# A change to a kernel

A Trainium2 kernel in raw Bass. Each change is traced through the code before it is run; then its result is given, and at the end why.

## The inputs

From the reference program:

~~~python
D_MODEL = 1024
BATCH = 1
SEQ = 256
DEPTH = 2
CHUNK = 64
D_MIX = D_MODEL
D_LRU = D_MIX // 2
LRU_BLOCKS = 8
LRU_BLOCK = D_LRU // LRU_BLOCKS
CONV_WIDTH = 4
LRU_C = 8.0
D_ATTN = D_MIX - D_LRU
HEAD_DIM = 64
N_Q_HEADS = D_ATTN // HEAD_DIM
N_KV_HEADS = 2
Q_PER_KV = N_Q_HEADS // N_KV_HEADS
D_KV = N_KV_HEADS * HEAD_DIM
WINDOW = 128
WINDOW_CHUNKS = WINDOW // CHUNK
BAND = WINDOW_CHUNKS * CHUNK
ROT_DIM = HEAD_DIM // 4
ROPE_THETA = 500000.0
MASK_VALUE = -1e30
OFF_GATE = D_LRU
OFF_Q = 2 * D_LRU
OFF_K = OFF_Q + D_ATTN
OFF_V = OFF_K + D_KV
D_IN = OFF_V + D_KV
D_FF = 2816
N_EXPERTS = 8
TOP_K = 2
D_FF_EXPERT = 2816
MOE_BLOCK = 256
N_DENSE = (DEPTH + 1) // 2
N_MOE = DEPTH // 2
DEEPNORM_ALPHA = (2 * DEPTH) ** 0.25
DEEPNORM_BETA = (8 * DEPTH) ** -0.25
LN_EPS = 1e-5
kernel_name = 'hybrid_rglru_swa_moe_deepnorm'
F32 = jnp.float32
~~~

The reference program's inputs, by name, type and shape:

~~~text
x: float32 [1, 256, 1024]
ln1_g: float32 [2, 1024]
ln1_b: float32 [2, 1024]
w_in: float32 [2, 1024, 1792]
conv_w: float32 [2, 4, 512]
conv_b: float32 [2, 512]
lru_wa: float32 [2, 8, 64, 64]
lru_ba: float32 [2, 512]
lru_wx: float32 [2, 8, 64, 64]
lru_bx: float32 [2, 512]
lru_lambda: float32 [2, 512]
attn_sink: float32 [2, 8]
w_out: float32 [2, 1024, 1024]
ln2_g: float32 [2, 1024]
ln2_b: float32 [2, 1024]
ffn_w_gate: float32 [1, 1024, 2816]
ffn_w_up: float32 [1, 1024, 2816]
ffn_w_down: float32 [1, 2816, 1024]
router_w: float32 [1, 1024, 8]
router_b: float32 [1, 8]
exp_w_gate: float32 [1, 8, 1024, 2816]
exp_w_up: float32 [1, 8, 1024, 2816]
exp_w_down: float32 [1, 8, 2816, 1024]
~~~

## The kernel

This version passes the check below. Parts that the changes do not touch are left out, as marked.

~~~python
from contextlib import ExitStack
import numpy as np
import concourse.bass as bass
from concourse import mybir
F32 = mybir.dt.float32
F32R = mybir.dt.float32r
I32 = mybir.dt.int32
U32 = mybir.dt.uint32
ALU = mybir.AluOpType
ACT = mybir.ActivationFunctionType
AX = mybir.AxisListType.X
P = 128
T = 256
NT = T // P
D = 1024
# ... lines 16 to 27 left out
NCH = F // FC
NE = 8
ALPHA = float((2 * DEPTH) ** 0.25)
# ... lines 31 to 33 left out
RING = 11
# ... lines 35 to 41 left out
FFP = 3 * NCH
# ... lines 43 to 63 left out
NARROW = 64
CLASSES = "WNWNWNWN"
NJ = len(CLASSES)
EXTRA = 8
# ... lines 68 to 73 left out
NTAB = NJ + EXTRA + 1
def piece_of(m):
    J, i = divmod(m, FFP)
# ... lines 77 to 94 left out
class Steps:
    def __init__(self, eng, sem):
        self.eng, self.sem, self.base, self.k = eng, sem, 0, 0
# ... lines 98 to 100 left out
    def mark(self, ins):
        self.k += 1
        ins.then_inc(self.sem, 1)
    def settle(self):
        self.eng.wait_ge(self.sem, self.base + self.k)
def build(nc, W, x_d, par_d, wbd_d, gb_d, cst_d, rt_d, out_d):
    with ExitStack() as ctx:
        def sb(name, shape, dt=F32):
            return ctx.enter_context(nc.sbuf_tensor(name, shape, dt))
        def sem(name):
            return ctx.enter_context(nc.semaphore(name))
# ... lines 112 to 131 left out
        bnst = sb("bnst", [P, NT, 2, 6])
        mv = sb("mv", [P, NT, 2])
        rstd = sb("rstd", [P, NT])
        eps = sb("eps", [P, 1])
# ... lines 136 to 142 left out
        S = sb("S", [P, NT, P])
        ST = sb("ST", [P, NT, P], F32R)
        he = sb("he", [P, FC])
        yh = sb("yh", [P, D], F32R)
        yl = sb("yl", [P, D], F32R)
# ... lines 148 to 151 left out
        acc = sb("acc", [P, NT, D])
# ... lines 153 to 160 left out
        def region(first, n, pat=None, **kw):
            r = scr[:, first:first + n]
# ... lines 163 to 187 left out
        def small(first, n, pat=None, **kw):
            r = msc[:, first:first + n]
            return r.rearrange(pat, **kw) if pat else r
        lg = small(0, 16, "p (t e) -> p t e", t=NT)
        mx8 = small(16, 16, "p (t e) -> p t e", t=NT)
        ix8 = small(32, 16, "p (t e) -> p t e", t=NT)
        ixf = small(48, 16, "p (t e) -> p t e", t=NT)
        oh = small(64, 32, "p (a t e) -> p a t e", a=2, t=NT)
        mk = small(96, 16, "p (t e) -> p t e", t=NT)
        tw = small(112, 8, "p (a t) -> p a t", a=4)
        wt_e = small(120, 16, "p (t e) -> p t e", t=NT)
        ps_e = small(136, 16, "p (t e) -> p t e", t=NT)
        wt = small(152, 2 * (NTAB + 1), "p (t e) -> p t e", t=NT)
        ps_ = small(188, 2 * NTAB, "p (t e) -> p t e", t=NT)
# ... lines 202 to 207 stand in the diff
        def grid(first):
            return tabs[:, first:first + NTAB * NE].rearrange("p (j e) -> p j e", j=NTAB)
        key, rank, small_e, job, cap = (tab(NE * i) for i in range(5))
        more1, more2, more, at1, at2 = (tab(NE * i) for i in range(5, 10))
        off, part, ej = (tab(80 + 20 * i, NTAB) for i in range(3))
# ... lines 213 to 217 left out
        dump = raw[RING - 1][:, D:2 * D]
        y32 = raw[RING - 1][:, 0:512]
        bank = ctx.enter_context(nc.psum_tensor("bank", [P, 8, 512], F32))
# ... lines 221 to 277 left out
        xTb_rdy = sem("xTb_rdy")
        yh_sb = sem("yh_sb")
        acc0_rdy = sem("acc0_rdy")
        p_rdy = sem("p_rdy")
        pt_ps = sem("pt_ps")
# ... lines 283 to 289 stand in the diff
        xb_rdy = sem("xb_rdy")
        var_rdy = sem("var_rdy")
        std_rdy = sem("std_rdy")
        gu0_ps = sem("gu0_ps")
        silu_rdy = sem("silu_rdy")
        h_rdy = sem("h_rdy")
# ... lines 296 to 305 left out
        cnt_rdy = sem("cnt_rdy")
        cnt_ps = sem("cnt_ps")
        pool_step = sem("pool_step")
        freed = sem("narrow_piece_freed")
        xr_sb = sem("xr_sb")
# ... lines 311 to 318 stand in the diff
        xgl_rdy = sem("xgl_rdy")
        st_ps = sem("st_ps")
        st_sb = sem("st_sb")
        yl_sb = sem("yl_sb")
        sc_ps = sem("sc_ps")
        acc_rdy = sem("acc_rdy")
        dve_step = sem("dve_step")
        dve_tail = sem("dve_tail")
        out_done = sem("out_done")
        block = ctx.enter_context(nc.Block())
        SB = (0, 1, 7, 6)
        LB = (6, 7, 0, 1)
        def xbank(t, g):
            return 6 * t + g
        @block.sync
        def _(sp):
            sp.dma_start(x[:, 0, :], x_d[0]).then_inc(x_in[0], 16)
            sp.dma_start(raw[0][:, 0:HW], W[0][:, 0:HW]).then_inc(first_half, 16)
            sp.dma_start(raw[0][:, HW:PW], W[0][:, HW:PW]).then_inc(raw_in[0], 16)
            sp.dma_start(x[:, 1, :], x_d[1]).then_inc(x_in[1], 16)
# ... lines 339 to 341 left out
            with sp.Fori(1, rounds) as r:
                for s in range(RING):
                    sp.wait_ge(used, r * (2 * RING) + 2 * (s + 1 - RING))
                    sp.dma_start(raw[s][:, :], W[bass.ds(r * RING + s, 1)].rearrange("a p n -> (a p) n")
                                 ).then_inc(raw_in[s], 16)
            for m in range(NJ * FFP):
# ... lines 348 to 354 left out
                elif m >= SLOTS:
# ... lines 356 to 358 left out
                    else:
                        sp.wait_ge(freed, n * FFP + i + 1)
# ... lines 361 to 368 left out
                sp.dma_start(piece_slot(s), W[bass.ds(base + (STREAM + i), 1)].rearrange("a p n -> (a p) n")
                             ).then_inc(raw_in[s], 16)
            sp.wait_ge(tab_rdy, 2)
            extra = sp.value_load(extra_i[0:1, 0:1], min_val=0, max_val=EXTRA)
            with sp.If(extra > 0):
                with sp.Fori(0, extra) as x_:
                    base = sp.value_load(jobs_i[0:1, bass.ds(x_ + NJ, 1)], min_val=0, max_val=(NE - 1) * FFP)
                    for i in range(FFP):
                        s = i % RING
                        held = i - RING + FFP
                        if i < RING:
                            held = max(held, max(range(SEQ.index(s), NJ * FFP, SLOTS)) - (NJ - 1) * FFP)
                        sp.wait_ge(freed, x_ * FFP + (held + 1 + FFP * (NJ // 2 - 1)))
                        sp.dma_start(raw[s][:, :], W[bass.ds(base + (STREAM + i), 1)].rearrange("a p n -> (a p) n")
                                     ).then_inc(raw_in[s], 16)
            for n in range(2):
                sp.wait_ge(x_rdy, 2 * (2 * DEPTH - 1) * NT + n + 1)
                sp.dma_start(out_d[1][:, n * 512:(n + 1) * 512],
                             acc[:, 1, n * 512:(n + 1) * 512]).then_inc(out_done, 16)
            sp.wait_ge(out_done, 16 * 2 * NT)
        @block.gpsimd
        def _(pool):
# ... lines 391 to 393 left out
            def low(p):
                for h in range(2):
                    pool.wait_ge(hi_rdy, 2 * p + h + 1)
                    nc.gpsimd.tensor_tensor(low_of(p)[:, h * HW:(h + 1) * HW], piece_slot(place(p)[0])[:, h * HW:(h + 1) * HW],
                                            whi[:, p % SPLIT, h * HW:(h + 1) * HW].bitcast(F32),
                                            ALU.subtract).then_inc(pool_lo, 1)
            def job_tables():
# ... lines 401 to 432 left out
                G.tensor_copy(jobs_i[:, 0:NJ], ej[:, 0:NJ]).then_inc(order_rdy, 1)
# ... lines 434 to 470 left out
                G.tensor_tensor(ps_, ps_, off.unsqueeze(1).broadcast_to([P, NT, NTAB]), ALU.add).then_inc(tab_rdy, 1)
                link(G.tensor_tensor(prod, in0, rows(key), ALU.mult))
                total(ej, prod, prod)
                G.tensor_copy(jobs_i[:, NJ:], ej[:, NJ:]).then_inc(tab_rdy, 1)
                by_token(wt[:, :, 1:NTAB + 1], wt_e).then_inc(tab_rdy, 1)
            for l in range(DEPTH):
# ... lines 477 to 490 left out
                else:
                    job_tables()
                    pool.wait_ge(freed, LAST_SPARE + (NJ // 2 - 1) * FFP + 1)
# ... lines 494 to 500 left out
        def _(pe):
# ... lines 502 to 692 left out
            def downmm(slot, wlow, k, parts, st, en, t, ns=(0, 1)):
# ... lines 694 to 696 left out
                for n in ns:
                    nc.tensor.matmul(bank[:, 2 + 2 * t + n, :], sh, wh[:, n * 512:(n + 1) * 512], start=st, stop=False,
                                     skip_group_check=True)
# ... lines 700 to 717 left out
            def dense():
# ... lines 719 to 732 left out
                def turn_h(c):
                    pe.wait_ge(h_rdy, NT * (c + 1))
# ... lines 735 to 744 left out
                for i, (kind, c) in enumerate(FFORDER[:T_MID]):
                    if i < 2:
                        continue
                    for t in range(NT):
# ... lines 749 to 756 left out
                        else:
                            if kind == "A":
                                pe.wait_ge(h_rdy, NT * (c - 1) + t + 1)
# ... lines 760 to 770 left out
                def turn_last(t):
                    pe.wait_ge(h_rdy, NT * (NCH - 1) + t + 1)
# ... lines 773 to 788 left out
            def gather(b, m):
                for k in range(4):
                    kk = 4 * b + k
                    for t in range(NT):
                        last = nc.tensor.matmul(bank[:, 4 + b, k * P:k * P + m], x[:, t, kk * P:(kk + 1) * P],
                                                S[:, t, 0:m], start=(t == 0), stop=(t == NT - 1))
                last.then_inc(xg_ps, 1)
            def gather_rows():
                for t in range(NT):
                    for n in range(2):
                        last = nc.tensor.matmul(bank[n * NARROW:(n + 1) * NARROW, 4, :], S[:, t, 0:NARROW],
                                                x[:, t, n * 512:(n + 1) * 512], start=t == 0, stop=t == NT - 1,
                                                skip_group_check=True)
# ... lines 802 to 807 left out
            def scatter_wide(t, n, b):
                nc.tensor.matmul(bank[:, b, :], ST[:, t, :], yh[:, n * 512:(n + 1) * 512], start=True, stop=False)
                nc.tensor.matmul(bank[:, b, :], ST[:, t, :], yl[:, n * 512:(n + 1) * 512], start=False,
                                 stop=True).then_inc(sc_ps, 1)
            def scatter_narrow(t):
                for n in range(2):
                    r = slice(n * NARROW, (n + 1) * NARROW)
                    nc.tensor.matmul(bank[:, 4 + n, :], ST[r, t, :], yh[r, 0:512], start=True, stop=False,
                                     skip_group_check=True)
                for n in range(2):
                    r = slice(n * NARROW, (n + 1) * NARROW)
                    nc.tensor.matmul(bank[:, 4 + n, :], ST[r, t, :], yl[r, 0:512], start=False, stop=True,
                                     skip_group_check=True).then_inc(sc_ps, 1)
            def narrow_piece(kind, c, slot, h):
                w = piece_slot(slot)
                for k in (2 * h, 2 * h + 1):
                    if kind == "D":
                        n = k % 2
                        last = nc.tensor.matmul(bank[n * NARROW:(n + 1) * NARROW, 2, :],
                                                hT[:, c % 2, h * NARROW:(h + 1) * NARROW],
                                                w[:, h * D + n * 512:h * D + (n + 1) * 512],
                                                start=c == 0 and h == 0, stop=c == NCH - 1 and h == 1,
                                                skip_group_check=True)
                        continue
                    kk = 4 * "AB".index(kind) + k
                    gu = w[:, k * 512:(k + 1) * 512].rearrange("p (a n) -> p a n", a=2)
                    for n in range(2):
                        last = nc.tensor.matmul(
                            bank[n * NARROW:(n + 1) * NARROW, c % 2, 0:FC].rearrange("p (a n) -> p a n", a=2),
# ... lines 837 to 843 stand in the diff
                        pe.wait_ge(yl_sb, J)
                        pe.wait_ge(st_sb, J)
                    else:
                        pe.wait_ge(acc_rdy, J * 4 - 2)
                    if wide_before:
                        scatter_wide(t, 0, 4)
                        scatter_wide(t, 1, 5)
# ... lines 851 to 856 stand in the diff
                        else:
                            for n in range(2):
                                last = nc.tensor.matmul(bank[n * NARROW:(n + 1) * NARROW, 7, t * P:(t + 1) * P],
# ... lines 860 to 866 stand in the diff
                    if wide_after:
                        gather(halves[i], WIDE)
                    elif halves[i] == 0:
                        gather_rows()
                    else:
                        turn_rows(J // 2 + 1)
            def wide_job(J, n, first):
                def turn_h(c):
                    pe.wait_ge(h_rdy, NT * NCH + J * NCH + c + 1)
                    transpose_h(lambda t, k: he[:, k * P:(k + 1) * P], 1)
                for i, (kind, c) in enumerate(FFORDER):
                    slot = (STREAM + n * FFP + i) % SPLIT
                    wl = low_slot(home(J, i)[0])
                    for h in range(2):
                        pe.wait_ge(lo_rdy, 2 * (STREAM + n * FFP + i) + h + 1)
                        if kind == "D":
                            if h == 0:
                                if c == 0:
                                    if first:
                                        pe.wait_ge(cnt_rdy, 1)
                                    else:
                                        pe.wait_ge(yl_sb, J)
# ... lines 889 to 893 left out
                                pe.wait_ge(xgl_rdy, 2 * n + "AB".index(kind) + 1)
                            for k in (2 * h, 2 * h + 1):
                                last = gate_up(slot, wl, "AB".index(kind), k, xgh, xgl, 0, c % 2)
                        last.then_inc(used, 1)
                        if i == T_MID and h == 0:
# ... lines 899 to 906 stand in the diff
                    gather_rows()
                    turn_rows(n + 1)
                def turn_h(c):
                    pe.wait_ge(h_rdy, J * NCH + (NT * NCH + c + 1))
                    for n in range(2):
                        last = nc.tensor.matmul(bank[n * NARROW:(n + 1) * NARROW, 6, 0:P],
                                                he[:, n * NARROW:(n + 1) * NARROW], ident[:], start=True, stop=True)
                    last.then_inc(hT_ps, 1)
                for i, (kind, c) in enumerate(FFORDER):
                    slot, there = home(J, i)
                    pe.wait_ge(raw_in[slot], there)
                    for h in range(2):
                        if kind == "D" and h == 0:
                            if c == 0:
                                pe.wait_ge(yl_sb, J)
                            pe.wait_ge(hT_sb, n * NCH + (c + 1))
                        if kind != "D" and c == 0 and h == 0:
                            pe.wait_ge(xg_sb, n + 1)
                        last = narrow_piece(kind, c, slot, h)
                        if h:
                            last.then_inc(freed, 1)
                        if i == T_MID and h == 0:
# ... lines 929 to 935 stand in the diff
                        if t == 1 and g == 1:
                            pe.wait_ge(xTb_rdy, 1)
                        else:
                            pe.wait_ge(xTa_rdy, 2 * t + g + 1)
# ... lines 940 to 966 left out
            gather(1, WIDE)
            for J in range(NJ):
                if J == NJ - 2:
                    extra = pe.value_load(extra_i[0:1, 0:1], min_val=0, max_val=EXTRA)
# ... lines 971 to 990 stand in the diff
            act.dma_start(ident[:], cst_d[:, 0:P]).then_inc(ident_in, 16)
            def hi_half(p, h):
                if p == 0 and h == 0:
                    act.wait_ge(first_half, 16)
# ... lines 995 to 998 left out
                nc.scalar.activation(whi[:, p % SPLIT, h * HW:(h + 1) * HW], piece_slot(place(p)[0])[:, h * HW:(h + 1) * HW],
                                     ACT.Copy).then_inc(hi_rdy, 1)
# ... lines 1001 to 1003 left out
            def split_x(ph, t, groups=(0, 1)):
                for g in groups:
                    act.wait_ge(xT_ps, 4 * ph + 2 * t + g + 1)
                    nc.scalar.activation(xTh[:, 4 * g:4 * g + 4, t * P:(t + 1) * P],
                                         bank[:, xbank(t, g), :].rearrange("p (k t) -> p k t", k=4),
                                         ACT.Copy).then_inc(xTh_rdy, 1)
            def std(ph, then_hi):
                for t in range(NT):
# ... lines 1012 to 1014 left out
                    nc.scalar.activation(rstd[:, t:t + 1], mv[:, t, 1:2], ACT.Sqrt, bias=eps[:, 0:1]).then_inc(std_rdy, 1)
# ... lines 1016 to 1019 left out
                    if ph == 2:
                        for g in range(2 - t):
                            act.wait_ge(xT_ps, 12 + 2 * t + g + 1)
                            nc.scalar.activation(xT[:, 4 * g:4 * g + 4, t * P:(t + 1) * P],
                                                 bank[:, xbank(t, g), :].rearrange("p (k t) -> p k t", k=4),
                                                 ACT.Copy).then_inc(xTa_rdy, 1)
            def mixer(l):
                p0 = l * (MIXP + FFP)
                if l == 0:
# ... lines 1029 to 1035 left out
                    nc.scalar.activation(nsp[:, 2], nsp[:, 1], ACT.Exp, scale=-1.0).then_inc(nsp_e, 1)
                hi(p0 + 2)
                def rows_out(j, b, o):
                    act.wait_ge(used, 2 * (p0 + j + 1))
                    nc.scalar.activation(qkv[:, :, o * 256:(o + 1) * 256],
                                         bank[:, b, :].rearrange("p (t n) -> p t n", t=NT),
                                         ACT.Copy).then_inc(qkv_sb, 1)
                    hi(p0 + j + 3)
                def sigmoids(cp):
                    for g in range(2):
                        b = cp if g == 0 else 7 - cp
                        act.wait_ge(gate_ps, 4 * l + 2 * cp + g + 1)
                        for c in range(2):
                            o = TAPS * CT + (1 + g) * CT + 2 * cp + c
                            last = nc.scalar.activation(ri[:, g, 2 * cp + c, :], bank[:, b, c * T:(c + 1) * T],
                                                        ACT.Sigmoid, bias=par[:, l, o:o + 1])
# ... lines 1052 to 1054 left out
                for t in range(NT):
                    nc.scalar.activation(qkv[:, t, 0:512], bank[:, 2 + t, :], ACT.Copy).then_inc(qkv_sb, 1)
                hi(p0 + 4)
                for j in range(2):
                    act.wait_ge(used, 2 * (p0 + j + 3))
                    nc.scalar.activation(up[:, 2 * j:2 * j + 2, TAPS:TAPS + T],
                                         bank[:, j, :].rearrange("p (c t) -> p c t", c=2), ACT.Copy).then_inc(u_sb, 1)
# ... lines 1062 to 1067 left out
                for g in range(2):
                    for c in (2 * g, 2 * g + 1):
                        nc.scalar.activation(avec[:, c, :], ri[:, 0, c, :], ACT.Exp, scale=nsp[:, 0, l, c:c + 1])
                    for c in (2 * g, 2 * g + 1):
                        last = nc.scalar.activation(tmp[:, c, :], ri[:, 0, c, :], ACT.Tanh,
                                                    scale=nsp[:, 1, l, c:c + 1])
# ... lines 1074 to 1080 left out
                for g in range(2):
                    act.wait_ge(v_rdy, 2 * l + g + 1)
                    nc.scalar.activation(ri[:, 0, 2 * g:2 * g + 2], tmp[:, 2 * g:2 * g + 2], ACT.Sqrt).then_inc(sq_rdy, 1)
                gelu(0)
                for b in range(2):
                    act.wait_ge(qT_ps, 3 * l + b + 1)
                    nc.scalar.activation(qT[:, 2 * b:2 * b + 2, :], bank[:, 3 + b, :].rearrange("p (r t) -> p r t", r=2),
                                         ACT.Copy).then_inc(qT_sb, 1)
                act.wait_ge(qT_ps, 3 * l + 3)
                nc.scalar.activation(kT[:, :, CH:CH + T], bank[:, 2, :].rearrange("p (g t) -> p g t", g=NKV),
                                     ACT.Copy).then_inc(qT_sb, 1)
# ... lines 1092 to 1094 left out
                nc.scalar.activation(xTh[:, 2:4, :], tmp[:, 2:4, :], ACT.Copy).then_inc(yh_rdy, 1)
                hi(p0 + 8)
                for b in range(4):
                    act.wait_ge(s_max, 5 * l + b + 1)
                    for r in range(4):
                        n = 4 * b + r
                        last = nc.scalar.activation(pr[:, b, r, :], bank[:, SB[b], r * P:(r + 1) * P], ACT.Exp,
                                                    bias=sm[:, 1, n:n + 1], scale=0.125, accum_out=sm[:, 2, n:n + 1])
# ... lines 1103 to 1107 left out
                for b in range(2):
                    act.wait_ge(pt_ps, 4 * l + b + 1)
                    nc.scalar.activation(pt[:, b], bank[:, SB[b], :].rearrange("p (r q) -> p r q", r=4),
                                         ACT.Copy).then_inc(pt_sb, 1)
                for g in range(2):
                    act.wait_ge(o_ps, 2 * l + g + 1)
                    nc.scalar.activation(xTh[:, 4 + 2 * g:6 + 2 * g, :],
                                         bank[:, g, :].rearrange("p (r t) -> p r t", r=2), ACT.Copy).then_inc(yh_rdy, 1)
                    hi_half(p0 + 10, g)
                hi(p0 + 11)
                nc.scalar.activation(junk[:, 2 * l:2 * l + 1], ident[:, 0:1], ACT.Sqrt)
                hi_half(p0 + 12, 0)
                std(2 * l, p0 + 12)
            def dense():
                def high_h(c):
                    act.wait_ge(hT_ps, c + 1)
                    nc.scalar.activation(hbuf[c % 2][0], bank[:, 6:8, 0:FC], ACT.Copy).then_inc(hTh_rdy, 1)
                def high_last(t):
# ... lines 1126 to 1129 left out
                    nc.scalar.activation(hbuf[(NCH - 1) % 2][0][:, t, :], bank[:, 6 + t, 0:FC],
                                         ACT.Copy).then_inc(hTh_rdy if t else hTh0_rdy, 1)
                nc.scalar.activation(junk[:, 4:5], ident[:, 0:1], ACT.Silu)
                for i in range(FFP):
# ... lines 1134 to 1148 left out
                    if i < NT:
                        act.wait_ge(x_rdy, 2 * (i + 1))
                        for n in range(2):
                            nc.scalar.activation(bank[:, 2 + 2 * i + n, :], x[:, i, n * 512:(n + 1) * 512], ACT.Copy,
                                                 scale=ALPHA).then_inc(seed_rdy, 1)
# ... lines 1154 to 1160 left out
                    if i == T_MID:
                        nc.scalar.activation(junk[:, 1:2], ident[:, 0:1], ACT.Sqrt)
# ... lines 1163 to 1169 left out
            for t in range(NT):
                nc.scalar.activation(acc[:, t, :], x[:, t, :], ACT.Copy, scale=ALPHA).then_inc(acc0_rdy, 1)
            def rows_wide(J, n):
                for b in range(2):
                    act.wait_ge(xg_ps, 2 * J + b + 1)
                    nc.scalar.activation(xgh[:, 4 * b:4 * b + 4], bank[:, 4 + b, :].rearrange("p (k s) -> p k s", k=4),
                                         ACT.Copy).then_inc(xgh_rdy, 1)
            def rows_out(J):
                act.wait_ge(tab_rdy, 3)
                act.wait_ge(xg_ps, 2 * J + 1)
                nc.scalar.activation(xr, bank[:, 4, :], ACT.Copy).then_inc(xr_sb, 1)
            def rows_narrow(J):
                act.wait_ge(xg_ps, 2 * J + 2)
                nc.scalar.activation(xg[:].rearrange("p (n j) s -> p n j s", n=2),
                                     bank[:, 5, :].rearrange("p (j n s) -> p n j s", j=4, n=2),
                                     ACT.Copy).then_inc(xg_sb, 1)
            def expert_split(J, n, i, h):
                q = STREAM + n * FFP + i
                if h == 0:
                    act.wait_ge(raw_in[home(J, i)[0]], home(J, i)[1])
# ... lines 1190 to 1197 stand in the diff
                if wide_before:
                    nc.scalar.activation(yh[:], bank[:, 2:4, :].rearrange("p b n -> p (b n)"), ACT.Copy).then_inc(yh_sb, 1)
                else:
                    nc.scalar.activation(yh[:, 0:512], bank[:, 2, :], ACT.Copy).then_inc(yh_sb, 1)
            def wide_job(J, n, first):
                def high_h(c):
                    act.wait_ge(hT_ps, NCH + J * NCH + c + 1)
                    nc.scalar.activation(hth[:, c % 2, :], bank[:, 6, 0:FC], ACT.Copy).then_inc(hTh_rdy, 1)
# ... lines 1206 to 1209 left out
                for i in range(FFP):
                    if i == 0 and not first:
                        act.wait_ge(freed, n * FFP)
# ... lines 1213 to 1217 left out
                    if i == ST_AT:
                        copy_ST(J)
                    if i == (FIRST_XR_AT if first else XR_AT):
# ... lines 1221 to 1230 left out
            def narrow_job(J, n, wide_before, next_wide):
                if not wide_before:
                    rows_out(J)
                    rows_narrow(J)
                def turned(c):
                    act.wait_ge(hT_ps, J * NCH + (NCH + c + 1))
                    nc.scalar.activation(hT[:, c % 2, 0:P], bank[:, 6, 0:P], ACT.Copy).then_inc(hT_sb, 1)
                def silu(c):
                    act.wait_ge(freed, n * FFP + (STEP[("B", c)] + 1))
                    nc.scalar.activation(he[:, 0:P], bank[:, c % 2, 0:P], ACT.Silu).then_inc(silu_rdy, 1)
                for i in range(FFP):
                    if i == 0:
                        if wide_before:
                            act.wait_ge(used, 2 * (STREAM + (n + 1) * FFP))
                        else:
                            act.wait_ge(freed, n * FFP)
                        y_high(J, wide_before)
                    if i in H_AT:
                        silu(H_AT[i])
# ... lines 1250 to 1256 stand in the diff
                        rows_wide(J + 1, n + 1)
                if next_wide:
                    for i in range(2):
                        for h in range(2):
                            expert_split(J + 1, n + 1, i, h)
            rows_wide(0, 0)
            nc.scalar.activation(junk[:, 5:6], ident[:, 0:1], ACT.Silu)
            for J in range(NJ):
                if CLASSES[J] == "W":
                    wide_job(J, J // 2, J == 0)
                else:
                    narrow_job(J, J // 2, True, J < NJ - 1)
            extra = act.value_load(extra_i[0:1, 0:1], min_val=0, max_val=EXTRA)
# ... lines 1270 to 1285 stand in the diff
                nc.scalar.activation(acc[:, 0, n * 512:(n + 1) * 512], bank[:, LB[n], :], ACT.Copy,
                                     scale=rstd[:, 0:1]).then_inc(xs_rdy, 1)
            for n in range(2):
                act.wait_ge(xb_rdy, n + 1)
                act.dma_start(out_d[0][:, n * 512:(n + 1) * 512], acc[:, 0, n * 512:(n + 1) * 512]).then_inc(out_done, 16)
        @block.vector
        def _(dve):
            chain = Steps(dve, dve_step)
            link = chain.link
            V = nc.vector
            def lo_half(p, h):
# ... lines 1297 to 1300 left out
                V.tensor_tensor(low_of(p)[:, h * HW:(h + 1) * HW], piece_slot(place(p)[0])[:, h * HW:(h + 1) * HW],
                                whi[:, p % SPLIT, h * HW:(h + 1) * HW].bitcast(F32),
                                ALU.subtract).then_inc(lo_rdy, 3 if after_pool else 1)
# ... lines 1304 to 1306 left out
            def split_x(ph, t, groups=(0, 1)):
                for g in groups:
                    dve.wait_ge(xTh_rdy, 4 * ph + 2 * t + g + 1)
                    V.tensor_tensor(xTl[:, 4 * g:4 * g + 4, t * P:(t + 1) * P],
                                    bank[:, xbank(t, g), :].rearrange("p (k t) -> p k t", k=4),
                                    xTh[:, 4 * g:4 * g + 4, t * P:(t + 1) * P].bitcast(F32),
                                    ALU.subtract).then_inc(xTl_rdy, 1)
# ... lines 1314 to 1317 left out
            def halves(t):
                return [(bank[:, 2 + 2 * t + n, :], slice(n * 512, (n + 1) * 512)) for n in range(2)]
            def residual(t):
                for y, at in halves(t):
                    V.scalar_tensor_tensor(y, x[:, t, at], ALPHA, y, ALU.mult, ALU.add).then_inc(res_rdy, 1)
            def norm(ph, last_piece):
                def sums(t):
# ... lines 1325 to 1328 left out
                    for n, (y, at) in enumerate(halves(t)):
                        chain.mark(V.bn_stats(bnst[:, t, n, :], y))
                def stats(t):
                    chain.settle()
                    V.bn_aggr(mv[:, t, :], bnst[:, t].rearrange("p a b -> p (a b)")).then_inc(var_rdy, 1)
                def scale(t):
                    dve.wait_ge(var_rdy, NT * ph + t + 1)
                    dve.wait_ge(gb_in, 16 * (ph + 1))
                    for y, at in halves(t):
                        chain.mark(V.scalar_tensor_tensor(y, y, mv[:, t, 0:1], gb[:, 0, at], ALU.subtract, ALU.mult))
                    dve.wait_ge(std_rdy, NT * ph + t + 1)
                    link(V.reciprocal(rstd[:, t:t + 1], rstd[:, t:t + 1]))
                    for y, at in halves(t):
                        V.scalar_tensor_tensor(x[:, t, at], y, rstd[:, t:t + 1], gb[:, 1, at],
# ... lines 1343 to 1345 left out
                scale(0)
# ... lines 1347 to 1352 left out
                scale(1)
# ... lines 1354 to 1377 left out
            def mixer(l):
                p0 = l * (MIXP + FFP)
                pl = par[:, l, :]
                if l == 0:
                    V.memset(htl[:, :, :].bitcast(F32), 0.0).then_inc(warm_rdy, 1)
                    V.memset(eps[:], EPS).then_inc(eps_rdy, 1)
# ... lines 1384 to 1387 left out
                dve.wait_ge(dve_step, chain.base + chain.k)
# ... lines 1389 to 1403 left out
                for j in range(2):
                    dve.wait_ge(u_sb, 2 * l + j + 1)
                    for tap in range(TAPS):
                        for c in (2 * j, 2 * j + 1):
                            w = pl[:, tap * CT + c:tap * CT + c + 1]
                            src = up[:, c, 1 + tap:1 + tap + T]
                            if tap == 0:
                                V.tensor_scalar(uc[:, c, :], src, w, pl[:, TAPS * CT + c:TAPS * CT + c + 1],
                                                ALU.mult, ALU.add).then_inc(chain.sem, 1)
                                chain.k += 1
                            else:
                                dve.wait_ge(chain.sem, chain.base + chain.k - 1)
                                ins = V.scalar_tensor_tensor(uc[:, c, :], src, w, uc[:, c, :], ALU.mult, ALU.add)
                                if tap == TAPS - 1:
                                    ins.then_inc(uc_rdy, 1)
                                    if c % 2 == 0:
                                        dve.wait_ge(chain.sem, chain.base + chain.k)
                                else:
                                    ins.then_inc(chain.sem, 1)
# ... lines 1423 to 1451 left out
                def low_y(g):
                    if g:
                        dve.wait_ge(yh_rdy, 3 * l + 1)
                    V.tensor_tensor(xTl[:, 2 * g:2 * g + 2, :], tmp[:, 2 * g:2 * g + 2, :],
                                    xTh[:, 2 * g:2 * g + 2, :].bitcast(F32), ALU.subtract).then_inc(yl_rdy, 1)
# ... lines 1457 to 1509 left out
                for g in range(2):
                    lo_half(p0 + 9, g)
                    dve.wait_ge(yh_rdy, 3 * l + 2 + g)
                    V.tensor_tensor(xTl[:, 4 + 2 * g:6 + 2 * g, :], bank[:, g, :].rearrange("p (r t) -> p r t", r=2),
                                    xTh[:, 4 + 2 * g:6 + 2 * g, :].bitcast(F32), ALU.subtract).then_inc(yl_rdy, 1)
# ... lines 1515 to 1520 left out
            def dense():
                def low_h(c):
                    dve.wait_ge(hTh_rdy, c + 1)
                    hh, hl = hbuf[c % 2]
                    V.tensor_tensor(hl, bank[:, 6:8, 0:FC], hh.bitcast(F32), ALU.subtract).then_inc(hTl_rdy, 1)
                def low_last(t):
# ... lines 1527 to 1531 left out
                    V.tensor_tensor(hl[:, t, :], bank[:, 6 + t, 0:FC], hh[:, t, :].bitcast(F32),
                                    ALU.subtract).then_inc(hTl_rdy if t else hTl0_rdy, 1)
                for i in range(FFP):
                    tiles = [0] if i == 0 else [] if i not in H_AT else range(0 if H_AT[i] else 1, NT)
                    for t in tiles:
                        dve.wait_ge(silu_rdy, NT * H_AT.get(i, 0) + t + 1)
                        V.tensor_tensor(hs[:, t, :], hs[:, t, :], bank[:, t, FC:2 * FC], ALU.mult).then_inc(h_rdy, 1)
# ... lines 1539 to 1563 left out
            V.tensor_tensor(tw[:, 0, :], mx8[:, :, 1], mx8[:, :, 0], ALU.subtract).then_inc(tw_in, 1)
# ... lines 1565 to 1573 left out
            def tables():
# ... lines 1575 to 1580 left out
                for t in range(NT):
                    link(V.tensor_scalar(wt_e[:, t], oh[:, 0, t, :], tw[:, 2, t:t + 1], None, ALU.mult))
                    ins = V.scalar_tensor_tensor(wt_e[:, t], oh[:, 1, t, :], tw[:, 3, t:t + 1], wt_e[:, t],
# ... lines 1584 to 1588 left out
            def one_hot(places, n):
                for t in range(NT):
                    ins = V.tensor_scalar(S[:, t, 0:n], iota[:, 0:n], places[t], None, ALU.is_equal)
                ins.then_inc(S_rdy, 1)
            def rows_wide(J, n):
                for b in range(2):
                    dve.wait_ge(xgh_rdy, 2 * n + b + 1)
                    V.tensor_tensor(xgl[:, 4 * b:4 * b + 4], bank[:, 4 + b, :].rearrange("p (k s) -> p k s", k=4),
                                    xgh[:, 4 * b:4 * b + 4].bitcast(F32), ALU.subtract).then_inc(xgl_rdy, 1)
            def add_up(count, t, n, b, w):
                dve.wait_ge(sc_ps, count)
                sl = acc[:, t, n * 512:(n + 1) * 512]
                V.scalar_tensor_tensor(sl, bank[:, b, :], w, sl, ALU.mult, ALU.add).then_inc(acc_rdy, 1)
            def expert_split(n, i, h):
# ... lines 1603 to 1606 left out
                V.tensor_tensor(low_slot(s)[:, h * HW:(h + 1) * HW], piece_slot(s)[:, h * HW:(h + 1) * HW],
                                whi[:, q % SPLIT, h * HW:(h + 1) * HW].bitcast(F32), ALU.subtract).then_inc(lo_rdy, 1)
            def y_low(J, wide_before):
                dve.wait_ge(yh_sb, J)
                if wide_before:
                    V.tensor_tensor(yl[:], bank[:, 2:4, :].rearrange("p b n -> p (b n)"), yh[:].bitcast(F32),
                                    ALU.subtract).then_inc(yl_sb, 1)
                else:
                    V.tensor_tensor(yl[:, 0:512], bank[:, 2, :], yh[:, 0:512].bitcast(F32),
                                    ALU.subtract).then_inc(yl_sb, 1)
            def wide_job(J, n, first):
                def make_h(c):
                    dve.wait_ge(silu_rdy, NT * NCH + J * NCH + c + 1)
                    V.tensor_tensor(he[:], he[:], bank[:, c % 2, FC:2 * FC], ALU.mult).then_inc(h_rdy, 1)
                def low_h(c):
                    dve.wait_ge(hTh_rdy, NCH + n * NCH + c + 1)
                    V.tensor_tensor(htl[:, c % 2, :], bank[:, 6, 0:FC], hth[:, c % 2, :].bitcast(F32),
                                    ALU.subtract).then_inc(hTl_rdy, 1)
                for i in range(FFP):
                    if i == 0 and not first:
# ... lines 1627 to 1631 left out
                    if i == (FIRST_S_AT if first else S_AT):
                        dve.wait_ge(st_ps, J + 1)
                        dve.wait_ge(tab_rdy, 1)
                        one_hot([ps_[:, t, J + 1:J + 2] for t in range(NT)], NARROW)
# ... lines 1636 to 1639 left out
                            low_h(NCH - 1)
                        if i == 1 and h == 0:
                            make_h(0)
                    if i in ACC_AT and not first:
                        t, g = ACC_AT[i]
# ... lines 1645 to 1651 stand in the diff
                    V.tensor_tensor(he[:, 0:P], he[:, 0:P], bank[:, c % 2, P:2 * P], ALU.mult).then_inc(h_rdy, 1)
                for i in range(FFP):
                    if i == 0:
                        y_low(J, wide_before)
                    if i in H_AT:
                        make_h(H_AT[i])
                    if i == S_AT and next_wide:
                        dve.wait_ge(st_ps, J + 1)
                        one_hot(places, WIDE)
                    if i == XG_WIDE_AT and next_wide:
                        rows_wide(J + 1, n + 1)
                    if i in ACC_AT:
                        t, g = ACC_AT[i]
                        add_up(J * 4 + (2 * t + g - 3), t, g, 4 + g, weight[t])
                if next_wide:
                    for i in range(2):
                        for h in range(2):
                            expert_split(n + 1, i, h)
# ... lines 1670 to 1675 left out
            for J in range(NJ):
# ... lines 1677 to 1680 left out
                else:
                    narrow_job(J, J // 2, True, J < NJ - 1, [wt[:, t, J:J + 1] for t in range(NT)],
                               [ps_[:, t, J + 1:J + 2] for t in range(NT)])
            extra = dve.value_load(extra_i[0:1, 0:1], min_val=0, max_val=EXTRA)
            c0 = chain.k
            LINKS = 2
# ... lines 1687 to 1719 stand in the diff
                        chain.mark(ins)
            chain.settle()
            dve.wait_ge(rs_rdy, NT)
            for n in range(2):
                V.scalar_tensor_tensor(acc[:, 1, n * 512:(n + 1) * 512], bank[:, LB[2 + n], :], rstd[:, 1:2],
                                       gbx[:, 1, n * 512:(n + 1) * 512], ALU.mult, ALU.add).then_inc(x_rdy, 1)
def pack_weights(v):
    W = np.empty((NPIECE, P, PW), np.float32)
    at = 0
    def ff(wg, wu, wd, at):
        g = wg.reshape(2, 4, P, NCH, FC)
        u = wu.reshape(2, 4, P, NCH, FC)
        d = wd.reshape(NCH, 2, P, D)
        for i, (kind, c) in enumerate(FFORDER):
            if kind == "D":
# ... lines 1735 to 1740 left out
    for l in range(DEPTH):
# ... lines 1742 to 1749 left out
        wo = v["w_out"][l].reshape(4, 2, P, D)
# ... lines 1751 to 1761 left out
def kernel(**inputs):
# ... lines 1763 to 1766 left out
    x = v["x"].reshape(NT, P, D)
# ... lines 1768 to 1780 left out
    gb = np.empty((2 * DEPTH, P, 2, D), np.float32)
# ... lines 1782 to 1807 left out
~~~

## The check

Each version is built for the chip and then run in the instruction-level simulator with its race detector on. The run must end, and the outputs must be finite and agree with the reference within bounds. A version can fail by a data race, a semaphore race, a deadlock, NaN or inf, wrong values, a read of memory that it has not written, or a refusal by the build. The simulator fills memory that was never written with NaN and refuses most reads of bytes that still belong to an earlier tile.

## Change 1, to the kernel above

~~~diff
--- before.py
+++ after.py
@@ -202,6 +202,8 @@
         wc = small(224, 2)
         pc = small(226, 2)
         cnt = small(228, NE)
+        wn = small(256, 2)
+        ws = small(258, 1)
         far = small(240, 16, "p (t e) -> p t e", t=NT)
         def tab(first, n=NE):
             return tabs[:, first:first + n]
@@ -283,7 +285,7 @@
         pt_sb = sem("pt_sb")
         pt2_sb = sem("pt2_sb")
         o_ps = sem("o_ps")
-        wc_rdy = sem("wc_rdy")
+        seeded = sem("seeded")
         rs_rdy = sem("rs_rdy")
         xc_rdy = sem("xc_rdy")
         xs_rdy = sem("xs_rdy")
@@ -311,8 +313,9 @@
         xg_sb = sem("xg_sb")
         hT_sb = sem("hT_sb")
         y_tail = sem("y_tail")
-        mean_last = sem("mean_last")
-        ss_last = sem("ss_last")
+        ws_sb = sem("ws_sb")
+        var_last = sem("var_last")
+        wn_rdy = sem("wn_rdy")
         S_rdy = sem("S_rdy")
         xg_ps = sem("xg_ps")
         xgh_rdy = sem("xgh_rdy")
@@ -837,7 +840,7 @@
                             xg[:, kk, :], gu[:, :, n * P:(n + 1) * P], start=kk == 0, stop=kk == KT - 1,
                             skip_group_check=True)
                 return last
-            def between(i, J, wide, wide_before, wide_after, first, last):
+            def between(i, J, wide, wide_before, wide_after, first, weight):
                 if i in SCAT_AFTER and not first:
                     t = SCAT_AFTER[i]
                     if t == 0:
@@ -851,6 +854,11 @@
                     else:
                         scatter_narrow(t)
                 if i == ST_AFTER:
+                    if weight:
+                        for n in range(2):
+                            for t in range(NT):
+                                nc.tensor.matmul(bank[n * NARROW:(n + 1) * NARROW, 7, NT * P:NT * P + 1],
+                                                 S[:, t, 0:NARROW], weight[t], start=t == 0, stop=t == NT - 1)
                     for t in range(NT):
                         if wide:
                             last = nc.tensor.transpose(bank[:, 7, t * P:(t + 1) * P], S[:, t, :], ident[:])
@@ -860,7 +868,7 @@
                                                         S[:, t, 0:NARROW], ident[:], start=True, stop=True)
                     last.then_inc(st_ps, 1)
                 halves = FIRST_GATHER_AFTER if first else GATHER_AFTER
-                if i in halves and not last:
+                if i in halves and not weight:
                     if not first:
                         pe.wait_ge(acc_rdy, J * 4)
                     pe.wait_ge(S_rdy, J + 2)
@@ -899,8 +907,8 @@
                             turn_h(NCH - 1)
                     if i in T_AFTER:
                         turn_h(T_AFTER[i])
-                    between(i, J, True, False, False, first, False)
-            def narrow_job(J, n, wide_before, wide_after):
+                    between(i, J, True, False, False, first, None)
+            def narrow_job(J, n, wide_before, wide_after, weight):
                 if not wide_before:
                     pe.wait_ge(acc_rdy, (J - 1) * 4)
                     pe.wait_ge(S_rdy, J + 1)
@@ -929,7 +937,7 @@
                             turn_h(NCH - 1)
                     if i in T_AFTER:
                         turn_h(T_AFTER[i])
-                    between(i, J, False, wide_before, wide_after, False, not wide_after)
+                    between(i, J, False, wide_before, wide_after, False, weight)
             def router():
                 def logits(t):
                     for g in range(2):
@@ -971,20 +979,23 @@
                 if CLASSES[J] == "W":
                     wide_job(J, J // 2, J == 0)
                 else:
-                    narrow_job(J, J // 2, True, J < NJ - 1)
+                    narrow_job(J, J // 2, True, J < NJ - 1,
+                               None if J < NJ - 1 else [wt[:, t, NJ:NJ + 1] for t in range(NT)])
             def spread(jobs):
                 pe.wait_ge(st_sb, jobs)
-                pe.wait_ge(y_tail, 1)
+                pe.wait_ge(y_tail, 2)
+                pe.wait_ge(seeded, 2 * NT)
                 for t in range(NT):
                     for n in range(2):
                         r = slice(n * NARROW, (n + 1) * NARROW)
                         nc.tensor.matmul(bank[:, LB[2 * t + n], :], ST[r, t, :].bitcast(F32), y32[r, :],
-                                         start=True, stop=True).then_inc(sc_ps, 1)
+                                         start=False, stop=True,
+                                         skip_group_check=True).then_inc(sc_ps, 1)
             with pe.If(extra < 1):
                 spread(NJ)
             with pe.Else():
                 with pe.Fori(0, extra) as x_:
-                    narrow_job(x_ + NJ, x_ + NJ // 2, False, False)
+                    narrow_job(x_ + NJ, x_ + NJ // 2, False, False, [wn[:, t:t + 1] for t in range(NT)])
                 spread(extra + NJ)
         @block.scalar
         def _(act):
@@ -1190,8 +1201,10 @@
                 act.wait_ge(used, 2 * (q - SPLIT) + h + 1)
                 nc.scalar.activation(whi[:, q % SPLIT, h * HW:(h + 1) * HW], piece_slot(home(J, i)[0])[:, h * HW:(h + 1) * HW],
                                      ACT.Copy).then_inc(hi_rdy, 1)
-            def copy_ST(J):
+            def copy_ST(J, weighted=False):
                 act.wait_ge(st_ps, J + 1)
+                if weighted:
+                    nc.scalar.activation(ws, bank[:, 7, NT * P:NT * P + 1], ACT.Copy).then_inc(ws_sb, 1)
                 nc.scalar.activation(ST[:], bank[:, 7, 0:2 * P].rearrange("p (t n) -> p t n", t=NT),
                                      ACT.Copy).then_inc(st_sb, 1)
             def y_high(J, wide_before):
@@ -1250,7 +1263,7 @@
                     if i in HT_AT:
                         turned(HT_AT[i])
                     if i == ST_AT:
-                        copy_ST(J)
+                        copy_ST(J, not next_wide)
                     if i == T_MID:
                         turned(NCH - 1)
                     if i == XG_WIDE_AT and next_wide:
@@ -1270,16 +1283,17 @@
             with act.If(extra > 0):
                 with act.Fori(0, extra) as x_:
                     narrow_job(x_ + NJ, x_ + NJ // 2, False, False)
+            act.wait_ge(acc_rdy, extra * 4 + (4 * NJ - 4))
+            act.wait_ge(hT_sb, extra * NCH + NJ // 2 * NCH)
+            for n in range(2):
+                nc.scalar.activation(bank[:, LB[n], :], acc[:, 0, n * 512:(n + 1) * 512], ACT.Copy).then_inc(seeded, 1)
             act.wait_ge(freed, extra * FFP + NJ // 2 * FFP)
-            nc.scalar.activation(y32, bank[:, 2, :], ACT.Copy).then_inc(y_tail, 1)
+            act.wait_ge(ws_sb, extra + 1)
+            nc.scalar.activation(y32[:, 0:256], bank[:, 2, 0:256], ACT.Copy, scale=ws).then_inc(y_tail, 1)
             nc.scalar.activation(junk[:, 3:4], ident[:, 0:1], ACT.Sqrt)
             for t in range(NT):
-                act.wait_ge(mean_last, t + 1)
-                nc.scalar.activation(dump.rearrange("p (b n) -> p b n", b=2), bank[:, LB[2 * t]:LB[2 * t] + 2, :],
-                                     ACT.Square, bias=mv[:, t, 0:1], accum_out=mv[:, t, 1:2]).then_inc(ss_last, 1)
-                act.wait_ge(ss_last, t + 1)
-                nc.scalar.activation(rstd[:, t:t + 1], mv[:, t, 1:2], ACT.Sqrt, bias=eps[:, 0:1],
-                                     scale=1.0 / D).then_inc(std_rdy, 1)
+                act.wait_ge(var_last, t + 1)
+                nc.scalar.activation(rstd[:, t:t + 1], mv[:, t, 1:2], ACT.Sqrt, bias=eps[:, 0:1]).then_inc(std_rdy, 1)
             act.wait_ge(rs_rdy, 1)
             for n in range(2):
                 act.wait_ge(xc_rdy, n + 1)
@@ -1645,7 +1659,7 @@
                         add_up(J * 4 + (2 * t + g - 3), t, g, 4 + g, wt[:, t, J:J + 1])
             def narrow_job(J, n, wide_before, next_wide, weight, places):
                 if not wide_before:
-                    dve.wait_ge(st_ps, J)
+                    dve.wait_ge(wn_rdy, J + (1 - NJ))
                     one_hot(places, NARROW)
                 def make_h(c):
                     dve.wait_ge(silu_rdy, J * NCH + (NT * NCH + c + 1))
@@ -1687,33 +1701,36 @@
             with dve.If(extra > 0):
                 with dve.Fori(0, extra) as x_:
                     chain.base, chain.k = x_ * LINKS + c0, 0
+                    dve.wait_ge(st_ps, x_ + NJ)
+                    V.tensor_copy(wn.unsqueeze(2), wt[:, :, bass.ds(x_ + (NJ + 1), 1)]).then_inc(wn_rdy, 1)
                     link(V.tensor_copy(wc.unsqueeze(2), wt[:, :, bass.ds(x_ + NJ, 1)]))
                     link(V.tensor_copy(pc.unsqueeze(2), ps_[:, :, bass.ds(x_ + NJ, 1)]))
                     narrow_job(x_ + NJ, x_ + NJ // 2, False, False, [wc[:, t:t + 1] for t in range(NT)],
                                [pc[:, t:t + 1] for t in range(NT)])
                     assert chain.k == LINKS
             chain.sem, chain.base, chain.k = dve_tail, 0, 0
-            V.tensor_copy(wc.unsqueeze(2), wt[:, :, bass.ds(extra + NJ, 1)]).then_inc(wc_rdy, 1)
-            dve.wait_ge(wc_rdy, 1)
             dve.wait_ge(acc_rdy, extra * 4 + (4 * NJ - 4))
+            dve.wait_ge(h_rdy, extra * NCH + (NJ + NT) * NCH)
+            for n in range(2):
+                V.tensor_copy(bank[:, LB[2 + n], :], acc[:, 1, n * 512:(n + 1) * 512]).then_inc(seeded, 1)
+            dve.wait_ge(freed, extra * FFP + NJ // 2 * FFP)
+            dve.wait_ge(ws_sb, extra + 1)
+            V.tensor_scalar(y32[:, 256:512], bank[:, 2, 256:512], ws, None, ALU.mult).then_inc(y_tail, 1)
             for t in range(NT):
                 for n in range(2):
                     dve.wait_ge(sc_ps, extra * 4 + (4 * NJ + 2 * t + n - 3))
-                    y = bank[:, LB[2 * t + n], :]
-                    chain.mark(V.scalar_tensor_tensor(y, y, wc[:, t:t + 1], acc[:, t, n * 512:(n + 1) * 512], ALU.mult,
-                                                      ALU.add, accum_out=bnst[:, t, n, 0:1]))
+                    chain.mark(V.bn_stats(bnst[:, t, n, :], bank[:, LB[2 * t + n], :]))
                 chain.settle()
-                V.tensor_scalar(mv[:, t, 0:1], bnst[:, t, 0, 0:1], bnst[:, t, 1, 0:1], -1.0 / D, ALU.add,
-                                ALU.mult).then_inc(mean_last, 1)
+                V.bn_aggr(mv[:, t, :], bnst[:, t].rearrange("p a b -> p (a b)")).then_inc(var_last, 1)
             dve.wait_ge(gb_in, 16 * 4)
-            dve.wait_ge(mean_last, NT)
+            dve.wait_ge(var_last, NT)
             for t in range(NT):
                 dve.wait_ge(std_rdy, NT * 3 + t + 1)
                 V.reciprocal(rstd[:, t:t + 1], rstd[:, t:t + 1]).then_inc(rs_rdy, 1)
                 for n in range(2):
                     y = bank[:, LB[2 * t + n], :]
                     ins = V.scalar_tensor_tensor(y, y, mv[:, t, 0:1], gbx[:, 0, n * 512:(n + 1) * 512],
-                                                 ALU.add, ALU.mult)
+                                                 ALU.subtract, ALU.mult)
                     if t == 0:
                         ins.then_inc(xc_rdy, 1)
                     else:
~~~

### Trace

1. The hunks in order.
- New `wn` (msc 256..257) and `ws` (msc 258).
- `wc_rdy` becomes `seeded`; `mean_last`, `ss_last` become `ws_sb`, `var_last`, `wn_rdy`.
- PE `between`: parameter `last` becomes `weight`; at `ST_AFTER`, four matmuls into bank 7 column 256; the gather test becomes `not weight`.
- PE `narrow_job` passes `weight`: `wt[:, t, 8:9]` for J = 7, `wn` for extra jobs.
- PE `spread`: waits `y_tail` 2 and `seeded` 4, and uses `start=False` into LB = (6, 7, 0, 1).
- ACT `copy_ST`: bank 7 column 256 to `ws`.
- ACT tail: seeds banks 6, 7 from `acc[:, 0]`, writes `y32[:, 0:256]` scaled by `ws`; Square removed.
- DVE: `wn` copy in the extra loop; seeds banks 0, 1; writes `y32[:, 256:512]`; `bn_stats`/`bn_aggr`.

2. Do `wn` and `ws` fit? `far` ends at 256, so nothing overlaps. The size of `msc` is in lines left out.

3. Is the gather test changed? Before, `last` was reassigned only inside `i == ST_AFTER`. Now J = 1, 3, 5 pass `None` and gather; J = 7 and extra jobs pass a list and skip. This equals the old `not wide_after`.

4. Do the seeds survive `spread`? The Trainium skill, "PSUM — Partial Sum Buffer", states that ScalarE and VectorE writes leave the written-bits alone, and that a matmul without the first flag adds where the bit is set and overwrites where it is clear. It also states that a first-flag matmul clears the bits of the whole bank on the quadrants it writes, and warns that only a seed of 0 is safe either way. The seeds here are `acc`, not 0. `spread` writes all 512 columns on 128 partitions, so each bank needs every bit set.

5. Bank 6 (t = 0, n = 0). The last PE writes come from the narrow `turn_h(NCH - 1)`: `bank[n * NARROW:(n + 1) * NARROW, 6, 0:P]` with `start=True, stop=True`. n = 0 clears quadrants 0 and 1 and sets columns 0..127; n = 1 does the same for quadrants 2 and 3. Columns 128..511 are left clear. In those columns `spread` overwrites the seed, so `acc[:, 0, 128:512]` is lost.

6. Bank 7 (t = 0, n = 1), job 7. The weight matmuls with `start=t == 0` set column 256. Then the narrow branch writes `7, t * P:(t + 1) * P` with `start=True`: t = 0 clears the bank on those quadrants and sets 0..127, t = 1 clears again and sets 128..255. The data of column 256 stays readable, so `ws` is right. At `spread` only 128..255 accumulate; 0..127 and 256..511 overwrite.

7. Banks 0 and 1 (t = 1). `narrow_piece` writes `bank[..., c % 2, 0:FC]` with `start=kk == 0`. DVE reads `P:2 * P` of it as the up half, so the written span is 256 columns. Columns 256..511 stay clear and lose the seed of `acc[:, 1]`. The printed `spread` has no earlier matmul that sets the bits, and the diff adds none. The seed holds ALPHA·x plus all earlier jobs, so the final norm sees mostly the last job's term alone. The values are finite and far off on every schedule.

8. Does a PSUM race come earlier, at the ACT seed of bank 6? `act.wait_ge(hT_sb, extra * NCH + NJ // 2 * NCH)`: four narrow jobs give 4·NCH increments for extra = 0, the last from `turned(NCH - 1)`, which reads bank 6 after `hT_ps`. That closes both the PE write and the ACT read.

9. ACT seed of bank 7. Its last readers are the two copies in `copy_ST(7)`, on the same engine, with no wait on `st_sb` or `ws_sb` before the seed. The `hT_sb` wait covers completion of `turned(NCH - 1)`, issued later if ST_AT precedes T_MID; those constants are left out. The PE write is covered by `act.wait_ge(st_ps, J + 1)`.

10. The reads of `acc`. Jobs 1..7 each add four times: 28 = `4 * NJ - 4`; each extra job adds 4. Both engines wait for that count. No later `add_up` exists.

11. DVE seeds of banks 0 and 1. `h_rdy` counts NT·NCH dense plus NCH per job, so `(NJ + NT) * NCH` is the last `make_h`. It waited on `silu_rdy`, which followed the `freed` of piece B of the last chunk. The ACT and DVE reads and PE writes of both banks are done by then.

12. Bank 2 is read by ACT (0:256) and DVE (256:512), each after `freed` and `ws_sb` only. Nothing orders the two reads against each other. The Trainium skill, "PSUM — Partial Sum Buffer", states that two engines on one bank and quadrant collide, read with read and disjoint columns included. On the chip this is a real hazard. Whether the simulator's detector reports two reads of disjoint bytes, the Trainium skill does not say. It would come before the output comparison.

13. The weight matmuls into bank 7 at `ST_AFTER` sit in front of the existing bank 7 matmuls, behind the same earlier waits. `wt[:, t, 8]` is column 1 + 7, job 7's weight, written by `by_token(...).then_inc(tab_rdy, 1)` as the third increment. ACT's `rows_out` waits `tab_rdy` 3, and PE waits `xg_sb` from the later `rows_narrow`; that chain orders the read provided the wide job calls them in the lines left out. In an extra job, bank 7 was read by `copy_ST(J - 1)`; PE has waited `hT_sb` of job J − 1's last chunk, the same dependence as step 9.

14. `wn`. Trip x_ = 0 waits `st_ps` 8, copies `wt[:, :, 9]`, then `one_hot` waits `wn_rdy` ≥ 8 + 1 − 8 = 1, and PE waits `S_rdy` J + 1. Trip 1 waits `st_ps` 9, which follows job 8's weight matmuls, since matmuls complete in program order. The highest index is 7 + 9 = 16 < 18. The dropped `st_ps` wait moved to the loop head.

15. `ws` is rewritten per weighted job by ACT and read only after `ws_sb` reaches extra + 1. `y_tail` gets two increments and `seeded` four, each waited at its full count. `y32` lies in `raw[RING - 1]`; both writers wait the final `freed`. No deadlock appears: the seeds depend on nothing from `spread`.

16. Statistics. `bn_aggr` gives mean and variance, so `ALU.subtract` and Sqrt without `1.0 / D` match `norm`. `var_last` orders `mv` for ACT and DVE. PSUM writes are fp32 and each DVE instruction has one PSUM tensor input.

17. Weighing. The unordered double read of bank 2 is a possible earlier stop, dependent on detector behaviour that is not established. The overwritten seeds of steps 5 to 7 are certain, and the simulator follows the written-bits. The forecast is finite but wrong output.

Verdict before the run: it gives wrong values (chance of passing: 9 in 100).

### Result

The version failed with a data race.

~~~text
PsumBankConflict: PSUM bank conflict (core 0): DVE READ(bank) and the earlier Activation READ(bank) both use PSUM bank 2, partitions 0-31, and nothing orders them: the earlier instruction is Activation instruction #759 and engine DVE is only synchronized with Activation instructions through #756.
Prior Instruction I-10698 : ACT Activation wait:S[ws_sb]>=R[Activation_tmp_10695] out=[dt.float32@raw10_set:[[2048, 128], [1, 256]]] in=[dt.float32@bank_set+1024:[[4096, 128], [1, 256]], 0, dt.float32@msc_set+258:[[272, 128], [1, 1]], 0] func=ActivationFunctionType.Copy  update:S[y_tail]++1
Current Instruction I-12551 : DVE TensorScalarPtr wait:S[ws_sb]>=R[DVE_tmp_12548] out=[dt.float32@raw10_set+256:[[2048, 128], [1, 256]]] in=[dt.float32@bank_set+1280:[[4096, 128], [1, 256]], dt.float32@msc_set+258:[[272, 128], [1, 1]]] op0=AluOpType.mult reverse0=False op1=AluOpType.bypass reverse1=False apply_transpose=False is_tensor_scalar_addr=False is_scalar_tensor_tensor=False is_tensor_tensor_scan=False negate_second_output=False  update:S[y_tail]++1
~~~

## Trying a fix

Step 12 found it: Activation #759 reads `bank` columns 0:256 of bank 2, DVE reads 256:512, and DVE is synchronized only through #756. DVE must wait for `y_tail` 1. The seeds of steps 5 to 7 need full-bank matmuls before them to set the written-bits.

~~~diff
--- before.py
+++ after.py
@@ -287,4 +287,5 @@
         o_ps = sem("o_ps")
         seeded = sem("seeded")
+        bits_set = sem("bits_set")
         rs_rdy = sem("rs_rdy")
         xc_rdy = sem("xc_rdy")
@@ -984,4 +985,7 @@
             def spread(jobs):
                 pe.wait_ge(st_sb, jobs)
+                for b in LB:
+                    nc.tensor.matmul(bank[:, b, :], ident[:], x[:, 0, 0:512], start=True, stop=True,
+                                     skip_group_check=True).then_inc(bits_set, 1)
                 pe.wait_ge(y_tail, 2)
                 pe.wait_ge(seeded, 2 * NT)
@@ -1286,4 +1290,5 @@
             act.wait_ge(acc_rdy, extra * 4 + (4 * NJ - 4))
             act.wait_ge(hT_sb, extra * NCH + NJ // 2 * NCH)
+            act.wait_ge(bits_set, 2)
             for n in range(2):
                 nc.scalar.activation(bank[:, LB[n], :], acc[:, 0, n * 512:(n + 1) * 512], ACT.Copy).then_inc(seeded, 1)
@@ -1712,8 +1717,10 @@
             dve.wait_ge(acc_rdy, extra * 4 + (4 * NJ - 4))
             dve.wait_ge(h_rdy, extra * NCH + (NJ + NT) * NCH)
+            dve.wait_ge(bits_set, 2 * NT)
             for n in range(2):
                 V.tensor_copy(bank[:, LB[2 + n], :], acc[:, 1, n * 512:(n + 1) * 512]).then_inc(seeded, 1)
             dve.wait_ge(freed, extra * FFP + NJ // 2 * FFP)
             dve.wait_ge(ws_sb, extra + 1)
+            dve.wait_ge(y_tail, 1)
             V.tensor_scalar(y32[:, 256:512], bank[:, 2, 256:512], ws, None, ALU.mult).then_inc(y_tail, 1)
             for t in range(NT):
~~~

The `y_tail` wait puts the DVE read of bank 2 after the Activation read. Four 512-column matmuls set every bit of banks 6, 7, 0 and 1, and the seeds then replace their data. PE has already waited for `h_rdy`, `hT_sb` and `st_sb`, so the banks are idle and no cycle forms. The remaining risks are one more semaphore, left-out lines and a second fault in the untested tail. Chance of passing: 84 in 100.

The patched version passed the check.

The run confirms that the patched version passes; it was not run on a chip. The `y_tail` wait cures the double read of bank 2 and gives up only the overlap of its two halves. DVE's `ws_sb` wait before it is now redundant. The four `bits_set` matmuls let the seeds stay in banks 6, 7, 0 and 1, at the cost of added PE work. No run tested them alone, so the seed loss is not proven.

## Why change 1 failed

The rule stands in the Trainium skill, "PSUM — Partial Sum Buffer": two engines on one bank and quadrant collide, read against read and disjoint columns included. Both reads can start once the same `freed` and `ws_sb` counts arrive, so overlap on a chip is likely, with a collision error and wrong data read (not run).

Before the change ACT alone made the tail read, and `y_low` reads bank 2 only after `dve.wait_ge(yh_sb, J)`.

The trace in hindsight. Step 12 found the exact pair and the rule, but left open whether the detector reports two reads of disjoint bytes. The message shows that it does, by bank and partitions. Step 17 went wrong in ranking the pair as "a possible earlier stop" below the overwritten seeds. The missing order is a property of the code on every schedule, and both reads precede `spread` through `y_tail`, so they are met before any value is compared. The printed code orders such read pairs on one bank: `y_low` behind `yh_sb`, `low_h` behind `hTh_rdy`, `rows_wide` behind `xgh_rdy`.

The counts in steps 5 to 7, 10, 11 and 14 hold on recount. The seed loss of steps 5 to 7 follows from the written-bits, but no run shows it: the race stopped the failing version first, and the patched version mends both at once.

To carry over. When a PSUM evacuation is split over ScalarE and VectorE, check that the halves lie in different banks or quadrants, or that one waits on the other's completion; disjoint columns and read-only access do not separate them. Rank such an unordered pair ahead of a value error that arises later in the kernel.
